# A change to a kernel

A Trainium2 kernel in raw Bass. Each change is traced through the code before it is run; then its result is given, and at the end why.

## The inputs

From the reference program:

~~~python
D_MODEL = 1024
BATCH = 1
SEQ = 256
DEPTH = 2
DEC_BATCH = 8
DEC_SEQ = 8
PAST_LEN = 2048
PAGE_SIZE = 128
D_MIX = 2 * D_MODEL
HG_WIDTH = D_MIX // 2
HG_KDIM = 128
HG_HEADS = HG_WIDTH // HG_KDIM
HG_VDIM = HG_WIDTH // HG_HEADS
HG_CHUNK = 32
LB_FLOOR = 1e-30
M_DINNER = D_MIX - HG_WIDTH
M_HEADDIM = 64
M_HEADS = M_DINNER // M_HEADDIM
M_DSTATE = 128
M_GROUPS = 2
CONV_W = 4
CONV_DIM = M_DINNER + 2 * M_GROUPS * M_DSTATE
M_CHUNK = 64
DT_MIN = 0.001
DT_MAX = 0.1
D_FF = 2816
EPS = 1e-6
PROJ_SIZES = (HG_HEADS * HG_KDIM, HG_HEADS * HG_KDIM, HG_HEADS * HG_VDIM, HG_HEADS * HG_VDIM, M_DINNER, CONV_DIM, M_HEADS)
D_PROJ = sum(PROJ_SIZES)
PROJ_SPLITS = tuple(int(s) for s in np.cumsum(PROJ_SIZES)[:-1])
kernel_name = "hymba_hgrn2_mamba2_macaron_step"
_drawn_inputs = setup_inputs
def setup_inputs(seed: int = 0) -> dict:
    key = jax.random.key(seed)
    ks = jax.random.split(key, 24)
    f32 = jnp.float32
    def nrm(k, shape, fan):
        return jax.random.normal(k, shape, f32) * (fan ** -0.5)
    def gauss(k, shape, s=1.0):
        return jax.random.normal(k, shape, f32) * s
    dt = jnp.exp(jax.random.uniform(ks[9], (DEPTH, M_HEADS), f32) * (math.log(DT_MAX) - math.log(DT_MIN)) + math.log(DT_MIN))
    return {
        "x_prompt": gauss(ks[0], (BATCH, SEQ, D_MODEL)),
        "x_sample": gauss(ks[1], (DEC_BATCH, DEC_SEQ, D_MODEL)),
        "state_hgrn": gauss(ks[2], (DEPTH, DEC_BATCH, HG_HEADS, HG_KDIM, HG_VDIM), 0.5),
        "state_ssm": gauss(ks[3], (DEPTH, DEC_BATCH, M_HEADS, M_HEADDIM, M_DSTATE), 0.5),
        "state_conv": gauss(ks[4], (DEPTH, DEC_BATCH, CONV_W - 1, CONV_DIM)),
        "w_in": nrm(ks[5], (DEPTH, D_MODEL, D_PROJ), D_MODEL),
        "hg_lb_logits": gauss(ks[6], (DEPTH, HG_HEADS * HG_KDIM)),
        "conv_w": nrm(ks[7], (DEPTH, CONV_W, CONV_DIM), CONV_W),
        "conv_b": gauss(ks[8], (DEPTH, CONV_DIM), 0.02),
        "dt_bias": dt + jnp.log(-jnp.expm1(-dt)),
        "a_log": jnp.log(jax.random.uniform(ks[10], (DEPTH, M_HEADS), f32, minval=1.0, maxval=16.0)),
        "d_skip": 1.0 + gauss(ks[11], (DEPTH, M_HEADS), 0.1),
        "hg_norm_w": 1.0 + gauss(ks[12], (DEPTH, HG_WIDTH), 0.05),
        "ssm_norm_w": 1.0 + gauss(ks[13], (DEPTH, M_DINNER), 0.05),
        "w_out": nrm(ks[14], (DEPTH, D_MIX, D_MODEL), D_MIX),
        "ffn1_w_gate": nrm(ks[15], (DEPTH, D_MODEL, D_FF), D_MODEL),
        "ffn1_w_up": nrm(ks[16], (DEPTH, D_MODEL, D_FF), D_MODEL),
        "ffn1_w_down": nrm(ks[17], (DEPTH, D_FF, D_MODEL), D_FF),
        "ffn2_w_gate": nrm(ks[18], (DEPTH, D_MODEL, D_FF), D_MODEL),
        "ffn2_w_up": nrm(ks[19], (DEPTH, D_MODEL, D_FF), D_MODEL),
        "ffn2_w_down": nrm(ks[20], (DEPTH, D_FF, D_MODEL), D_FF),
        "norm_gain": 1.0 + gauss(ks[21], (DEPTH, 6, D_MODEL), 0.05),
    }
def setup_inputs(seed=0):
    import zlib
    import numpy as np
    out = dict(_drawn_inputs(seed))
    spreads = {}
    factors = {}
    for name, (base, spread) in spreads.items():
        noise = np.random.default_rng([zlib.crc32(name.encode()), seed]).standard_normal(out[name].shape)
        drawn = base * np.exp(spread * noise) if base else spread * noise
        out[name] = __import__('jax').numpy.asarray(drawn.astype(out[name].dtype))
    for name, factor in factors.items():
        out[name] = (out[name] * factor).astype(out[name].dtype)
    return out
~~~

## The kernel

This version passes the check below. Parts that the changes do not touch are left out, as marked.

~~~python
from contextlib import ExitStack
import concourse.bass as bass
from concourse import mybir
F32 = mybir.dt.float32
F32R = mybir.dt.float32r
I32 = mybir.dt.int32
U8 = mybir.dt.uint8
ACT = mybir.ActivationFunctionType
ALU = mybir.AluOpType
ds = bass.ds
P = 128
LAYERS = 2
D = 1024
DT_ = D // P
SEQ = 256
NB, SL = 8, 8
NS = NB * SL
T = SEQ + NS
FF = 2816
FT = FF // P
KD = 128
HH_ = 8
HG = 4
MH, HD = 16, 64
PAIRS = MH // 2
CT = 12
CW = 4
PADP = CW - 1 + SEQ
PADS = CW - 1 + SL
XBW = PADP + NB * PADS
# ... lines 31 to 36 left out
UNIT = 2048
U_UP1 = 0
U_DOWN1 = U_UP1 + FT
U_IN = U_DOWN1 + FT // 2
U_OUT = U_IN + 26
U_UP2 = U_OUT + 8
U_DOWN2 = U_UP2 + FT
UNITS = U_DOWN2 + FT // 2
LEVELS = (1, 2, 4, 8, 16, 32, 64)
SLOT_HEADS = (2, 1, 1)
# ... lines 47 to 51 left out
TILES = ((0, 128), (128, 128), (256, 64))
TURNS = (0, 2, 1)
SPARE = ((0, 0, 192), (1, 192, 128))
ROWS = ((slice(0, 128), slice(0, 2)), (slice(0, 64), slice(2, 3)))
class Signal:
    def __init__(self, ctx, nc, name, per_layer, before=0):
        self.sem = ctx.enter_context(nc.semaphore(name))
        self.per_layer, self.before = per_layer, before
    def after(self, l, n):
        return l * self.per_layer + (n + self.before)
# ... lines 62 to 64 left out
def build(nc, a, o, ctx):
    base = (nc.sbuf_base + 31) // 32 * 32
    top = nc.sbuf_usable_end
    def place(name, shape, dtype, at):
        size = 4 if dtype in (F32, F32R, I32) else 1
        n = size
        for s in shape[1:]:
            n *= s
        assert at + n <= top, (name, at + n, top)
        return nc.alloc_sbuf_tensor_at(name, shape, dtype, offset=at), (at + n + 31) // 32 * 32
    at = base
    X, at = place("X", [P, DT_, T], F32, at)
    at_xh = at
    XH, at = place("XH", [P, DT_, T], F32R, at)
    at_xl = at
    XL, at = place("XL", [P, DT_, T], F32R, at)
    at_hh = at
    HH, at = place("HH", [P, FT, T], F32R, at)
    at_hl = at
    HL, at = place("HL", [P, FT, T], F32R, at)
    RAW, at = place("RAW", [P, 2, UNIT], F32, at)
    WH, at = place("WH", [P, 2, UNIT], F32R, at)
    WL, at = place("WL", [P, 2, UNIT], F32R, at)
    IDENT, at = place("IDENT", [P, P], F32, at)
    ONES, at = place("ONES", [P, P], F32, at)
    TRI, at = place("TRI", [P, P], F32, at)
    USTR, at = place("USTR", [P, P], F32, at)
    TRI8, at = place("TRI8", [NS, NS], F32, at)
# ... lines 93 to 98 stand in the diff
    EPST, at = place("EPST", [P, 1], F32, at)
    FREE, at = place("FREE", [P, 1], F32, at)
    FREEV, at = place("FREEV", [P, 1], F32, at)
    ROOT, at = place("ROOT", [P, T], F32, at)
    RINV, at = place("RINV", [P, T], F32, at)
    WDT, at = place("WDT", [P, DT_, MH], F32, at)
# ... lines 105 to 111 stand in the diff
    PROWB, e = place("PROWB", [48, LAYERS, P], F32, e)
    IT, e = place("IT", [P, P], I32, e)
# ... lines 114 to 119 left out
    FB, e = place("FB", [NS, 2, NB], F32, e)
# ... lines 121 to 132 left out
    PRE1, _ = place("PRE1", [P, HG, T], F32, at_hh + 8 * T * 4)
    KF1, _ = place("KF1", [P, HG, T], F32, at_hh + 12 * T * 4)
    QF1, _ = place("QF1", [P, HG, T], F32, at_hl + 8 * T * 4)
    VF1, _ = place("VF1", [P, HG, T], F32, at_hl + 12 * T * 4)
    GO1, _ = place("GO1", [P, HG, T], F32, at_hl + 4 * T * 4)
# ... lines 138 to 140 left out
    SQO, _ = place("SQO", [P, HG, T], F32, at_w)
    RTO, _ = place("RTO", [P, T], F32, at_w + HG * T * 4)
    VF0, e = place("VF0", [P, HG, T], F32, e)
    PROJ = ((PRE0, KF0, QF0, VF0, GO0), (PRE1, KF1, QF1, VF1, GO1))
# ... lines 145 to 157 left out
    at_acc = e
    ACC, e = place("ACC", [P, 2, 4, XBW], F32, e)
    XC, e = place("XC", [P, CT, T], F32, e)
    Z, _ = place("Z", [P, PAIRS, T], F32, at_hl + 8 * T * 4)
    at_dtx = e
    DTX, e = place("DTX", [P, 3, MH * HD], F32, e)
    BTOK, e = place("BTOK", [P, 3, 2 * P], F32, e)
    GM, em = place("GM", [P, 3, 2, P], F32, at_hh + tail + NB * KD * 4)
    assert em <= at_hl
# ... lines 167 to 173 stand in the diff
    CO, _ = place("CO", [27, CT * P], F32, at_hh + 8 * T * 4)
# ... lines 175 to 190 stand in the diff
    def gain(i, k):
        return PAR[:, C_GAIN + 8 * i + k:C_GAIN + 8 * i + k + 1]
    def col(c):
        return PAR[:, c:c + 1]
    def sig(name, per_layer=0, before=0):
        return Signal(ctx, nc, name, per_layer, before)
# ... lines 197 to 205 left out
    const_step = sig("const_step")
# ... lines 207 to 209 left out
    unit_done = sig("unit_done", UNITS, 2)
# ... lines 211 to 248 left out
    hs_stored = tuple(sig(f"hs_stored{s}", 2 * 16 * n, 16) for s, n in enumerate(SLOT_HEADS))
# ... lines 250 to 263 left out
    wdt_in = sig("wdt_in", 16)
    dtp_ready = sig("dtp_ready", 1)
# ... lines 266 to 272 stand in the diff
    pads_ready = sig("pads_ready", 3)
    xb_ready = sig("xb_ready", 12)
# ... lines 275 to 279 left out
    csturn_ready = sig("csturn_ready", 1)
    co_ready = sig("co_ready", 1)
    co_stored = sig("co_stored", 32)
    xturn_ready = sig("xturn_ready", 3)
    dtx_ready = sig("dtx_ready", 3)
# ... lines 285 to 297 stand in the diff
    hts_turned = sig("hts_turned", PAIRS)
    hts_ready = sig("hts_ready", PAIRS)
    y_ready = sig("y_ready", PAIRS)
    y2_ready = sig("y2_ready", PAIRS)
# ... lines 302 to 308 stand in the diff
    yz_ready = sig("yz_ready", 2)
    sqs_ready = sig("sqs_ready", 2)
# ... lines 311 to 313 left out
    ysn_ready = sig("ysn_ready", PAIRS)
# ... lines 315 to 320 left out
    def unit(u0, i=None, step=2):
        if i is None:
            return u0 % 2, u0, u0 // 2
        return u0 % 2, i * step + u0, i * (step // 2) + u0 // 2
    @block.sync
    def _(sp):
# ... lines 327 to 346 left out
        def fetch_columns(l, w, u, c0):
            slot, n, _ = u
            sp.wait_ge(lo_ready.sem, lo_ready.after(l, n) + (1 - 2))
            src = w[ds(l, 1), :, ds(c0, 256)].rearrange("o (k p) c -> p (o k) c", p=P)
            sp.dma_start(RAW[:, slot, :].rearrange("p (k c) -> p k c", c=256), src).then_inc(raw_landed[slot].sem, 16)
        def fetch_rows(l, w, u, r0):
            slot, n, _ = u
            sp.wait_ge(lo_ready.sem, lo_ready.after(l, n) + (1 - 2))
            src = w[ds(l, 1), ds(r0, 256), :].rearrange("o (k p) c -> p (o k) c", p=P)
            sp.dma_start(RAW[:, slot, :].rearrange("p (k c) -> p k c", c=D), src).then_inc(raw_landed[slot].sem, 16)
        def ffn(l, up, down, g, u_, d):
            for j in range(FT // 2):
                fetch_columns(l, a[g], unit(up, j), j * 256)
                fetch_columns(l, a[u_], unit(up + 1, j), j * 256)
            for j in range(5):
# ... lines 362 to 367 stand in the diff
                for c, c0 in enumerate((COL_F, COL_Q, COL_V, COL_GO)):
                    for s in range(2):
                        fetch_columns(l, a["w_in"], unit(U_IN + 2 * c + s, g, 8), g * 512 + (c0 + 256 * s))
            for first, n, c0 in ((U_IN + 16, 3, COL_X), (U_IN + 22, 2, COL_Z)):
# ... lines 372 to 380 stand in the diff
            dst = (o["y_prompt"][0][n * P:(n + 1) * P, :] if n < 2 else o["y_sample"].rearrange("b t d -> (b t) d"))
            sp.dma_start(dst, YROW[0:TILES[n][1], n, :]).then_inc(y_stored.sem, 16)
        sp.wait_ge(y_stored.sem, 48)
    @block.gpsimd
    def _(pool):
        nc.gpsimd.iota(IT[:], pattern=[[1, P]], base=0, channel_multiplier=0).then_inc(iota_done.sem, 1)
        nc.gpsimd.iota(IS[:], pattern=[[0, P]], base=0, channel_multiplier=1).then_inc(iota_done.sem, 1)
        nc.gpsimd.iota(IBK[:], pattern=[[-SL, NB]], base=0, channel_multiplier=1).then_inc(iota_done.sem, 1)
        def blocked(src, n):
            return (src.rearrange("p (o v) -> p o v", o=1).broadcast_to([NS, NB, n]),
                    BLK[:].rearrange("p (b o) -> p b o", o=1).broadcast_to([NS, NB, n]))
        def hgrn(l, g):
# ... lines 393 to 401 left out
            for h in range(HG):
# ... lines 403 to 413 left out
                nc.gpsimd.tensor_tensor(
# ... lines 415 to 420 stand in the diff
                                    ONES[:, 0:1].rearrange("p (a b) -> p a b", a=1).broadcast_to([P, CT, 3]),
                                    ALU.mult).then_inc(cs_ready.sem, 1)
# ... lines 423 to 429 stand in the diff
                pool.wait_ge(dtx_ready.sem, dtx_ready.after(l, j + 1))
                nc.gpsimd.tensor_tensor(
                    WX[0:tn, n, :].rearrange("p (h d) -> p h d", d=HD),
# ... lines 433 to 444 stand in the diff
                nc.gpsimd.tensor_tensor(SR[:, par], SG[:, par],
                                        RINV[:].rearrange("p (o t) -> p o t", o=1).broadcast_to([P, 2, T]),
# ... lines 447 to 458 left out
    def _(act):
        def copy(out, in_, scale=1.0):
            return nc.scalar.activation(out, in_, ACT.Copy, scale=scale)
# ... lines 462 to 469 left out
        for n, (t0, tn) in enumerate(TILES):
# ... lines 471 to 587 left out
        def hgrn(l, g):
# ... lines 589 to 633 left out
            if g == 1:
                act.wait_ge(hs_stored[2].sem, hs_stored[2].after(l, 16))
            copy(HH[:, 4 * g:4 * g + 4, :], SQO[:]).then_inc(ohh_ready.sem, 1)
        def softplus(l):
            for f in range(2):
                for r, n in ROWS:
                    if f == 0:
                        act.wait_ge(dt_step.sem, dt_step.after(l, 4))
                        nc.scalar.activation(DTW[r, 2, n], DTW[r, 1, n], ACT.Exp).then_inc(dt_exp.sem, 1)
# ... lines 643 to 658 stand in the diff
            conv_silu(l, 0)
# ... lines 660 to 663 left out
            gate(l, 3)
# ... lines 665 to 677 stand in the diff
                tn = TILES[n][1]
                act.wait_ge(xturn_ready.sem, xturn_ready.after(l, j + 1))
                copy(BTOK[0:tn, n, :], PS[0:tn, 5 if j == 1 else 2, 0:2 * P]).then_inc(btok_ready.sem, 1)
            act.wait_ge(ht1p_ready.sem, ht1p_ready.after(l, 1))
            copy(HT1[:].rearrange("p (g c) -> p g c", g=2), PS[:, 0:2, :]).then_inc(ht1_ready.sem, 1)
            act.wait_ge(csturn_ready.sem, csturn_ready.after(l, 1))
            copy(CO[:].rearrange("p (b c) -> p b c", b=3), PS[0:27, 5:8, :]).then_inc(co_ready.sem, 1)
# ... lines 685 to 710 stand in the diff
            split_hi(l, unit(U_OUT + 2))
            split_hi(l, unit(U_OUT + 3))
# ... lines 713 to 717 left out
            for c in range(4):
                act.wait_ge(ysn_ready.sem, ysn_ready.after(l, 2 * c + 2))
                copy(HH[:, 8 + 2 * c:10 + 2 * c, :], Z[:, 2 * c:2 * c + 2]).then_inc(yh_ready.sem, 1)
            for s in ms_stored + sp_stored:
                act.wait_ge(s.sem, s.after(l, s.per_layer))
# ... lines 723 to 749 left out
        for n, (t0, tn) in enumerate(TILES):
# ... lines 751 to 753 left out
    def _(dve):
        V = nc.vector
        def split_lo(l, u):
            slot, n, _ = u
# ... lines 758 to 778 left out
        dve.wait_ge(const_step.sem, 8)
        V.scalar_tensor_tensor(TRI8[:], FIX[0:NS, 0:NS], 8.0, TRI[0:NS, 0:NS], ALU.is_lt, ALU.mult).then_inc(const_step.sem, 1)
        V.scalar_tensor_tensor(USTR8[:], FIX[0:NS, 0:NS], 8.0, USTR[0:NS, 0:NS], ALU.is_lt, ALU.mult).then_inc(const_step.sem, 1)
        V.tensor_tensor(FIT[:], FIX[:], TRI[:], ALU.mult).then_inc(const_step.sem, 1)
        dve.wait_ge(const_step.sem, 11)
        for i in range(8):
            V.tensor_scalar(FGE[:, i], FIT[:], float(1 << i), None, ALU.is_ge).then_inc(const_step.sem, 1)
        dve.wait_ge(const_step.sem, 19)
        V.tensor_copy(MASK[:, 0], IDENT[:]).then_inc(const_step.sem, 1)
        V.tensor_tensor(MASK[:, 1:8], FGE[:, 0:7], FGE[:, 1:8], ALU.subtract).then_inc(const_step.sem, 1)
        V.tensor_scalar(FB[:, 0], IBK[:], 0.0, None, ALU.is_ge).then_inc(const_step.sem, 1)
        V.tensor_scalar(FB[:, 1], IBK[:], float(SL), None, ALU.is_ge).then_inc(const_step.sem, 1)
# ... lines 791 to 796 stand in the diff
        pa = PS[:, 6, 0:2 * NROW_A].rearrange("p (l c) -> p l c", l=2)
# ... lines 798 to 805 left out
        V.tensor_tensor(LBW[:, 3], LBW[:, 0], LBW[:, 2], ALU.subtract).then_inc(lb_step.sem, 1)
        V.tensor_tensor(LBW[:, 4], LBW[:, 1], LBW[:, 2], ALU.subtract).then_inc(lb_step.sem, 1)
# ... lines 808 to 850 left out
        def post_norm(l, i, last_unit, then=None):
# ... lines 852 to 859 left out
            def add(c):
# ... lines 861 to 912 left out
        def decays(l, g):
            pre, kf = PROJ[g][0:2]
            dve.wait_ge(fsig_ready.sem, fsig_ready.after(l, g * 4 + 4))
            for h in range(HG):
                w = [col(g * 4 + (b + h)) for b in (C_OML, C_LBF)]
                V.tensor_scalar(pre[:, h], pre[:, h], w[0], w[1], ALU.mult, ALU.add).then_inc(fk_ready.sem, 1)
                V.tensor_scalar(kf[:, h], kf[:, h], w[0], None, ALU.mult).then_inc(fk_ready.sem, 1)
# ... lines 920 to 928 left out
        def hgrn(l, g):
            PRE, KF, QF, _, GO = PROJ[g]
# ... lines 931 to 936 left out
            for i, m in enumerate(LEVELS, 1):
                w1, w2 = halves(W[:, i % 2], m)
                k1, _ = halves(KF[:], m)
                _, q2 = halves(QF[:], m)
                s1, _ = halves(SUF[:], m)
# ... lines 942 to 1004 left out
        def dt_rest(l):
            def step(k, f):
                dve.wait_ge(dt_step.sem, dt_step.after(l, 2 * k))
                for r, n in ROWS:
                    f(r, n).then_inc(dt_step.sem, 1)
# ... lines 1010 to 1014 left out
            step(6, lambda r, n: V.scalar_tensor_tensor(DTW[r, 3, n], DTW[r, 1, n], 0.0, DTW[r, 3, n], ALU.is_equal, ALU.add))
            step(7, lambda r, n: V.tensor_tensor(DTW[r, 3, n], DTW[r, 3, n], DTW[r, 2, n], ALU.mult))
            step(8, lambda r, n: V.scalar_tensor_tensor(DTT[r, n], DTW[r, 0, n], 0.0, DTW[r, 3, n], ALU.max, ALU.add))
# ... lines 1018 to 1042 stand in the diff
                b = 3 if j == 1 else 0
                V.tensor_tensor(DTX[0:tn, n, :].rearrange("p (h d) -> p h d", d=HD),
                                PS[0:tn, b:b + 2, :].rearrange("p b (h d) -> p (b h) d", d=HD),
                                DTT[0:tn, n, :].rearrange("p (h o) -> p h o", o=1).broadcast_to([tn, MH, HD]),
                                ALU.mult).then_inc(dtx_ready.sem, 1)
                dve.wait_ge(g_ready.sem, g_ready.after(l, j + 1))
                tri = TRI if n < 2 else TRI8
                V.tensor_tensor(GM[0:tn, n, :, 0:tn], PS[0:tn, 6 + j % 2, 0:2 * P].rearrange("p (g t) -> p g t", g=2)[:, :, 0:tn],
                                tri[:].rearrange("p (o t) -> p o t", o=1).broadcast_to([tn, 2, tn]), ALU.mult).then_inc(gm_ready.sem, 1)
# ... lines 1052 to 1087 stand in the diff
                V.tensor_tensor(Z[:, 4 * g:4 * g + 4], XC[:, 4 * g:4 * g + 4], Z[:, 4 * g:4 * g + 4], ALU.mult).then_inc(yz_ready.sem, 1)
            split_lo(l, unit(U_OUT + 2))
            split_lo(l, unit(U_OUT + 3))
# ... lines 1091 to 1095 left out
            for c in range(4):
                dve.wait_ge(yh_ready.sem, yh_ready.after(l, c + 1))
                V.tensor_tensor(HL[:, 8 + 2 * c:10 + 2 * c, :], Z[:, 2 * c:2 * c + 2], HH[:, 8 + 2 * c:10 + 2 * c, :].bitcast(F32),
                                ALU.subtract).then_inc(yl_ready.sem, 1)
# ... lines 1100 to 1129 left out
    def _(pe):
        pe.wait_ge(consts_done.sem, 1)
        pe.wait_ge(x_rows_in.sem, 32)
        for n, (t0, tn) in enumerate(TILES):
# ... lines 1134 to 1143 left out
        for _ in range(2):
# ... lines 1145 to 1150 left out
        def by_columns(l, u, banks, arriving=None):
            slot, n, _ = u
# ... lines 1153 to 1159 left out
        def by_rows(l, u, k, first=False, last_=False):
            slot, n, _ = u
# ... lines 1162 to 1168 left out
        def stat(l, n, sem, per_tile, bank=0):
# ... lines 1170 to 1204 left out
        def turn(src, n, bank, sem):
            t0, tn = TILES[n]
# ... lines 1207 to 1319 left out
        def mamba(l):
            for j in range(1, 4):
# ... lines 1322 to 1326 left out
                by_columns(l, unit(U_IN + 22 + j), (b, b + 1))
            pe.wait_ge(ohg_ready.sem, ohg_ready.after(l, 8))
# ... lines 1329 to 1360 stand in the diff
                    pe.wait_ge(gm_ready.sem, gm_ready.after(l, 1))
                for k in range(10):
                    c = (k % 4) * P
                    q = pe.transpose(PS[0:tn, (b + k // 4) if k < 8 else bb, c:c + P], XC[:, k, t0:t0 + tn], IDENT[:])
# ... lines 1365 to 1369 left out
            pe.wait_ge(wx_ready.sem, wx_ready.after(l, 1))
# ... lines 1371 to 1375 left out
            pe.wait_ge(btok_ready.sem, btok_ready.after(l, 3))
            pe.wait_ge(cs_ready.sem, cs_ready.after(l, 2))
            for c in range(CT):
                q = pe.transpose(PS[0:27, 5 + c // 4, (c % 4) * P:(c % 4 + 1) * P], CS[:, c, :], IDENT[:])
            q.then_inc(csturn_ready.sem, 1)
            pe.wait_ge(co_ready.sem, co_ready.after(l, 1))
            pe.wait_ge(wx_ready.sem, wx_ready.after(l, 3))
# ... lines 1383 to 1424 stand in the diff
            by_rows(l, unit(U_OUT + 1), 2)
            pe.wait_ge(sqs_ready.sem, sqs_ready.after(l, 2))
            for g in range(2):
                for b, t, n in SPARE:
                    for k in range(4):
                        q = pe.matmul(PS[:, b + 4 * g, T:T + n], ONES[:], SQS[:, 4 * g + k, t:t + n], start=False, stop=(k == 3),
# ... lines 1431 to 1475 left out
~~~

## The check

Each version is built for the chip and then run in the instruction-level simulator with its race detector on. The run must end, and the outputs must be finite and agree with the reference within bounds. A version can fail by a data race, a semaphore race, a deadlock, NaN or inf, wrong values, a read of memory that it has not written, or a refusal by the build. The simulator fills memory that was never written with NaN and refuses most reads of bytes that still belong to an earlier tile.

## Change 1, to the kernel above

~~~diff
--- before.py
+++ after.py
@@ -93,6 +93,7 @@
     USTR8, at = place("USTR8", [NS, NS], F32, at)
     MASK, at = place("MASK", [P, 8, P], U8, at)
     BLK, at = place("BLK", [NS, NB], F32, at)
+    BLK4, at = place("BLK4", [NS, NB // 2], F32, at)
     SEL, at = place("SEL", [P, HG, P], F32, at)
     PALL, at = place("PALL", [P, LAYERS, C_END], F32, at)
     PAR, at = place("PAR", [P, C_END], F32, at)
@@ -105,7 +106,8 @@
     DTT, at = place("DTT", [P, 3, MH], F32, at)
     DTW, at = place("DTW", [P, 5, 3, MH], F32, at)
     AT, at = place("AT", [P, 3, MH], F32, at)
-    REM, at = place("REM", [P, 3, MH], F32, at)
+    REM, at = place("REM", [P, 4, MH], F32, at)
+    CUMS, at = place("CUMS", [P, 3, MH], F32, at)
     arena = at
     XROW, e = place("XROW", [P, 3, D], F32, arena)
     PROWA, e = place("PROWA", [NROW_A, LAYERS, P], F32, e)
@@ -167,7 +169,9 @@
     CROW, ec = place("CROW", [NB * 3 * 4, CT * P // 4], F32, at_hh + tail + (NB + HG) * KD * 4)
     assert ec <= at_hl
     CS, e2 = place("CS", [P, CT, 27], F32, at_acc)
-    SIN2, _ = place("SIN2", [P, NB, KD], F32, at_acc)
+    SIN2, e6 = place("SIN2", [P, NB, KD], F32, at_acc)
+    WXB, e6 = place("WXB", [P, MH * HD], F32, e6)
+    assert e6 <= at_acc + 2 * 4 * XBW * 4
     SIN = (SIN0, SIN1, SIN2)
     HSIN2 = [place(f"HSIN2{g}", [P, NB, KD], F32, at_hh + (4, 12)[g] * T * 4)[0] for g in range(2)]
     HSIN = [(SIN0, SIN1, s) for s in HSIN2]
@@ -175,16 +179,15 @@
     WX, e3 = place("WX", [P, 3, MH * HD], F32, at_xb)
     HT1, e3 = place("HT1", [P, MH * HD], F32, e3)
     assert e3 <= at_xb + CT * XBW * 4
-    L1, e4 = place("L1", [P, 2, 2, P], F32, at_xh)
-    L1S, e4 = place("L1S", [NS, 2, NS], F32, e4)
-    ST, e4 = place("ST", [P, 2, 2, P], F32, e4)
-    STS, e4 = place("STS", [NS, 2, NS], F32, e4)
+    ST, e4 = place("ST", [P, 2, 2, 2, P], F32, at_xh)
+    STS, e4 = place("STS", [NS, 2, 2, NS], F32, e4)
     EC, e4 = place("EC", [P, 2, T], F32, e4)
     Y2, e4 = place("Y2", [P, T], F32, e4)
     SP, e4 = place("SP", [P, 2, P], F32, e4)
     assert e4 <= at_xl
     HTS, e5 = place("HTS", [P, NB, P], F32, at_xl)
-    BMK, e5 = place("BMK", [NS, NB, P], F32, e5)
+    BMK, e5 = place("BMK", [NS, NB // 2, P], F32, e5)
+    CUMT, e5 = place("CUMT", [32 + MH, T], F32, e5)
     assert e5 <= at_hh
     SQS, _ = place("SQS", [P, PAIRS, T], F32, at_xb)
     PS = ctx.enter_context(nc.psum_tensor("PS", [P, 8, 512], F32))
@@ -266,7 +269,8 @@
     dt_step = sig("dt_step", 20)
     dt_exp = sig("dt_exp", 4)
     remp_ready = sig("remp_ready", 1)
-    rem_ready = sig("rem_ready", 2)
+    rem_ready = sig("rem_ready", 3)
+    cum_ready = sig("cum_ready", 4)
     crow_in = sig("crow_in", 16)
     cturn_ready = sig("cturn_ready", 1)
     zeros_ready = sig("zeros_ready", 1)
@@ -285,13 +289,13 @@
     btok_ready = sig("btok_ready", 3)
     g_ready = sig("g_ready", 3)
     gm_ready = sig("gm_ready", 3)
-    wx_ready = sig("wx_ready", 3)
+    wx_ready = sig("wx_ready", 4)
     bmk_ready = sig("bmk_ready", 2)
     ht1p_ready = sig("ht1p_ready", 1)
     ht1_ready = sig("ht1_ready", 1)
-    l1_ready = sig("l1_ready", 2 * PAIRS)
+    span_ready = sig("span_ready", 2 * PAIRS)
     seg_ready = sig("seg_ready", PAIRS)
-    e_ready = sig("e_ready", 3 * PAIRS)
+    e_ready = sig("e_ready", 4 * PAIRS)
     st_ready = sig("st_ready", 2 * PAIRS)
     ms_in = tuple(sig(f"ms_in{s}", 16 * n) for s, n in enumerate((3, 3, 2)))
     ms_stored = tuple(sig(f"ms_stored{s}", 16 * n, 16) for s, n in enumerate((3, 3, 2)))
@@ -302,7 +306,7 @@
     ydone = sig("ydone", PAIRS)
     ystep = sig("ystep", 2 * PAIRS)
     supd_ready = sig("supd_ready", PAIRS)
-    spc_ready = sig("spc_ready", PAIRS)
+    sdecayed = sig("sdecayed", PAIRS)
     spn_ready = sig("spn_ready", PAIRS)
     ssm_new = sig("ssm_new", PAIRS)
     sp_stored = (sig("sp_stored0", 4 * 16, 16), sig("sp_stored1", 4 * 16, 16))
@@ -362,6 +366,18 @@
                 fetch_rows(l, a[d], unit(down, j), j * 512)
                 fetch_rows(l, a[d], unit(down + 1, j), j * 512 + 256)
             fetch_rows(l, a[d], unit(down + 10), 10 * 256)
+        def ssm_state_in(l, i):
+            sp.wait_ge(ms_stored[i % 3].sem, ms_stored[i % 3].after(l, i // 3 * 16))
+            sp.dma_start(SIN[i % 3][:],
+                         a["state_ssm"][ds(l, 1), :, 2 * i:2 * i + 2].rearrange("o b h p n -> (h p) (o b) n")
+                         ).then_inc(ms_in[i % 3].sem, 16)
+        def ssm_states_out(l, i):
+            sp.wait_ge(spn_ready.sem, spn_ready.after(l, i + 1))
+            sp.dma_start(o["ssm_prompt"][ds(l, 1), 0, 2 * i:2 * i + 2].rearrange("o h p n -> (o h p) n"),
+                         SP[:, i % 2, :]).then_inc(sp_stored[i % 2].sem, 16)
+            sp.wait_ge(ssm_new.sem, ssm_new.after(l, i + 1))
+            sp.dma_start(o["ssm_sample"][ds(l, 1), :, 2 * i:2 * i + 2].rearrange("o b h p n -> (h p) (o b) n"),
+                         SIN[i % 3][:]).then_inc(ms_stored[i % 3].sem, 16)
         for l in range(LAYERS):
             ffn(l, U_UP1, U_DOWN1, "ffn1_w_gate", "ffn1_w_up", "ffn1_w_down")
             for g in range(2):
@@ -372,9 +388,22 @@
                 for i in range(n):
                     for s in range(2):
                         fetch_columns(l, a["w_in"], unit(first + s, i), i * 512 + (c0 + 256 * s))
-            for i in range(4):
+            for s in hs_stored:
+                sp.wait_ge(s.sem, s.after(l, s.per_layer))
+            ssm_state_in(l, 0)
+            ssm_state_in(l, 1)
+            for i in range(2):
                 fetch_rows(l, a["w_out"], unit(U_OUT, i), i * 512)
                 fetch_rows(l, a["w_out"], unit(U_OUT + 1, i), i * 512 + 256)
+            sp.wait_ge(csturn_ready.sem, csturn_ready.after(l, 1))
+            ssm_state_in(l, 2)
+            for i in range(PAIRS):
+                ssm_states_out(l, i)
+                if i + 3 < PAIRS:
+                    ssm_state_in(l, i + 3)
+            for i in range(2):
+                fetch_rows(l, a["w_out"], unit(U_OUT + 4, i), i * 512 + 1024)
+                fetch_rows(l, a["w_out"], unit(U_OUT + 5, i), i * 512 + 1280)
             ffn(l, U_UP2, U_DOWN2, "ffn2_w_gate", "ffn2_w_up", "ffn2_w_down")
         for n in range(3):
             sp.wait_ge(yout_ready.sem, n + 1)
@@ -415,6 +444,10 @@
                     s[:], s[:],
                     PROJ[g][0][:, h, SEQ + SL - 1:T:SL].rearrange("p (b o) -> p b o", o=1).broadcast_to([P, NB, KD]),
                     ALU.mult).then_inc(decayed.sem, 1)
+        def blocked_keys(g):
+            nc.gpsimd.tensor_tensor(
+                BMK[:], BTOK[0:NS, 2, g * P:(g + 1) * P].rearrange("p (o v) -> p o v", o=1).broadcast_to([NS, NB // 2, P]),
+                BLK4[:].rearrange("p (b o) -> p b o", o=1).broadcast_to([NS, NB // 2, P]), ALU.mult).then_inc(bmk_ready.sem, 1)
         def mamba(l):
             pool.wait_ge(xc_ready.sem, xc_ready.after(l, 6))
             nc.gpsimd.tensor_tensor(CS[:, :, 0:3], XB[:, :, SEQ:PADP],
@@ -423,7 +456,7 @@
             nc.gpsimd.tensor_copy(
                 CS[:, :, 3:27].rearrange("p c (b j) -> p c b j", j=3),
                 XB[:, :, PADP:].rearrange("p c (b j) -> p c b j", j=PADS)[:, :, :, SL:]).then_inc(cs_ready.sem, 1)
-            pool.wait_ge(rem_ready.sem, rem_ready.after(l, 2))
+            pool.wait_ge(rem_ready.sem, rem_ready.after(l, 3))
             pool.wait_ge(cs_ready.sem, cs_ready.after(l, 2))
             for j, n in enumerate(TURNS):
                 tn = TILES[n][1]
@@ -433,12 +466,22 @@
                     DTX[0:tn, n, :].rearrange("p (h d) -> p h d", d=HD),
                     REM[0:tn, n, :].rearrange("p (h o) -> p h o", o=1).broadcast_to([tn, MH, HD]),
                     ALU.mult).then_inc(wx_ready.sem, 1)
-            for g in range(2):
-                pool.wait_ge(btok_ready.sem, btok_ready.after(l, 3))
-                if g:
+            nc.gpsimd.tensor_tensor(
+                WXB[:].rearrange("p (h d) -> p h d", d=HD), DTX[:, 0, :].rearrange("p (h d) -> p h d", d=HD),
+                REM[:, 3, :].rearrange("p (h o) -> p h o", o=1).broadcast_to([P, MH, HD]), ALU.mult).then_inc(wx_ready.sem, 1)
+            pool.wait_ge(btok_ready.sem, btok_ready.after(l, 3))
+            blocked_keys(0)
+            for i in range(PAIRS):
+                pool.wait_ge(hts_turned.sem, hts_turned.after(l, i + 1))
+                pool.wait_ge(e_ready.sem, e_ready.after(l, 4 * i + 4))
+                s = SIN[i % 3]
+                nc.gpsimd.tensor_tensor(
+                    s[:], s[:],
+                    EC[:, i % 2, SEQ + SL - 1:T:SL].rearrange("p (b o) -> p b o", o=1).broadcast_to([P, NB, P]),
+                    ALU.mult).then_inc(sdecayed.sem, 1)
+                if i == 3:
                     pool.wait_ge(supd_ready.sem, supd_ready.after(l, 4))
-                nc.gpsimd.tensor_tensor(BMK[:], *blocked(BTOK[0:NS, 2, g * P:(g + 1) * P], P),
-                                        ALU.mult).then_inc(bmk_ready.sem, 1)
+                    blocked_keys(1)
         def ffn(l, f):
             def pair(j, par):
                 pool.wait_ge(sg_ready.sem, sg_ready.after(l, j) + 1)
@@ -643,16 +686,7 @@
                     else:
                         act.wait_ge(dt_exp.sem, dt_exp.after(l, 2))
                         nc.scalar.activation(DTW[r, 3, n], DTW[r, 2, n], ACT.Ln, bias=1.0).then_inc(dt_exp.sem, 1)
-        def ssm_state_in(l, i):
-            act.wait_ge(ms_stored[i % 3].sem, ms_stored[i % 3].after(l, i // 3 * 16))
-            act.dma_start(SIN[i % 3][:],
-                          a["state_ssm"][ds(l, 1), :, 2 * i:2 * i + 2].rearrange("o b h p n -> (h p) (o b) n")
-                          ).then_inc(ms_in[i % 3].sem, 16)
         def mamba(l):
-            for s in hs_stored:
-                act.wait_ge(s.sem, s.after(l, s.per_layer))
-            ssm_state_in(l, 0)
-            ssm_state_in(l, 1)
             act.wait_ge(ohl_ready.sem, ohl_ready.after(l, 2))
             gate(l, 1)
             newest_tap(l, 1)
@@ -665,13 +699,24 @@
             act.wait_ge(remp_ready.sem, remp_ready.after(l, 1))
             for k, (r, n) in enumerate(ROWS):
                 nc.scalar.activation(REM[r, n], PS[r, 1, 0:48].rearrange("p (n h) -> p n h", h=MH)[:, n], ACT.Exp).then_inc(rem_ready.sem, 1)
+            nc.scalar.activation(REM[:, 3], PS[:, 1, 48:64], ACT.Exp).then_inc(rem_ready.sem, 1)
+            for r in (slice(0, MH), slice(32, 32 + MH)):
+                copy(CUMT[r, :], PS[r, 0, 0:T]).then_inc(cum_ready.sem, 1)
+            for r, n in ROWS:
+                copy(CUMS[r, n], PS[r, 1, 64:112].rearrange("p (n h) -> p n h", h=MH)[:, n]).then_inc(cum_ready.sem, 1)
             def decays(i):
-                act.wait_ge(seg_ready.sem, seg_ready.after(l, i + 1))
-                if i:
-                    act.wait_ge(y_ready.sem, y_ready.after(l, i))
-                nc.scalar.activation(ST[:].rearrange("p n h t -> p (n h t)"), PS[:, 4, :], ACT.Exp).then_inc(e_ready.sem, 1)
-                nc.scalar.activation(STS[:].rearrange("p h t -> p (h t)"), PS[0:NS, 5, 0:P], ACT.Exp).then_inc(e_ready.sem, 1)
-                nc.scalar.activation(EC[:, i % 2], PS[:, 5, P:P + T], ACT.Exp).then_inc(e_ready.sem, 1)
+                act.wait_ge(span_ready.sem, span_ready.after(l, 2 * i + 1))
+                nc.scalar.activation(ST[:, i % 2].rearrange("p n h t -> p (n h t)"), ST[:, i % 2].rearrange("p n h t -> p (n h t)"), ACT.Exp
+                                     ).then_inc(e_ready.sem, 1)
+                act.wait_ge(span_ready.sem, span_ready.after(l, 2 * i + 2))
+                nc.scalar.activation(STS[:, i % 2].rearrange("p h t -> p (h t)"), STS[:, i % 2].rearrange("p h t -> p (h t)"), ACT.Exp
+                                     ).then_inc(e_ready.sem, 1)
+                if i > 1:
+                    act.wait_ge(ystep.sem, ystep.after(l, 2 * i - 2))
+                    act.wait_ge(sdecayed.sem, sdecayed.after(l, i - 1))
+                for h in range(2):
+                    r = slice(HD * h, HD * h + HD)
+                    nc.scalar.activation(EC[r, i % 2], PS[r, 4 + h, 0:T], ACT.Exp).then_inc(e_ready.sem, 1)
             decays(0)
             conv_silu(l, 2)
             for j, n in enumerate(TURNS):
@@ -685,26 +730,13 @@
             act.wait_ge(co_ready.sem, co_ready.after(l, 1))
             act.dma_start(o["conv_prompt"][ds(l, 1), 0].rearrange("o j c -> (o j) c"), CO[0:3, :]).then_inc(co_stored.sem, 16)
             act.dma_start(o["conv_sample"][ds(l, 1)].rearrange("o b j c -> (o b j) c"), CO[3:27, :]).then_inc(co_stored.sem, 16)
-            ssm_state_in(l, 2)
-            def states_out(i):
-                act.wait_ge(spn_ready.sem, spn_ready.after(l, i + 1))
-                act.dma_start(o["ssm_prompt"][ds(l, 1), 0, 2 * i:2 * i + 2].rearrange("o h p n -> (o h p) n"),
-                              SP[:, i % 2, :]).then_inc(sp_stored[i % 2].sem, 16)
-                act.wait_ge(ssm_new.sem, ssm_new.after(l, i + 1))
-                act.dma_start(o["ssm_sample"][ds(l, 1), :, 2 * i:2 * i + 2].rearrange("o b h p n -> (h p) (o b) n"),
-                              SIN[i % 3][:]).then_inc(ms_stored[i % 3].sem, 16)
             for i in range(PAIRS):
+                if i + 1 < PAIRS:
+                    decays(i + 1)
                 act.wait_ge(hts_turned.sem, hts_turned.after(l, i + 1))
                 if i:
                     act.wait_ge(y2_ready.sem, y2_ready.after(l, i))
                 copy(HTS[:].rearrange("p (c b) n -> p c (b n)", c=2), PS[:, 6:8, :]).then_inc(hts_ready.sem, 1)
-                if i:
-                    states_out(i - 1)
-                if i + 1 < PAIRS:
-                    decays(i + 1)
-                if i and i + 2 < PAIRS:
-                    ssm_state_in(l, i + 2)
-            states_out(PAIRS - 1)
             for g in range(2):
                 act.wait_ge(yz_ready.sem, yz_ready.after(l, g + 1))
                 nc.scalar.activation(SQS[:, 4 * g:4 * g + 4], Z[:, 4 * g:4 * g + 4], ACT.Square).then_inc(sqs_ready.sem, 1)
@@ -791,6 +823,9 @@
         for h in range(HG):
             V.tensor_scalar(SEL[:, h], IS[:], 32.0 * h, None, ALU.is_equal).then_inc(const_step.sem, 1)
         dve.wait_ge(const_step.sem, 23 + HG)
+        for h in range(2):
+            r, c = slice(32 * h, 32 * h + 32), slice(4 * h, 4 * h + 4)
+            V.tensor_tensor(BLK4[r], FB[r, 0, c], FB[r, 1, c], ALU.subtract).then_inc(const_step.sem, 1)
         V.tensor_tensor(BLK[:], FB[:, 0], FB[:, 1], ALU.subtract).then_inc(consts_done.sem, 1)
         dve.wait_ge(params_in.sem, 16 * 12)
         dve.wait_ge(params_turned.sem, 1)
@@ -1018,25 +1053,25 @@
             step(9, lambda r, n: V.tensor_tensor(
                 AT[r, n], DTT[r, n],
                 PAR[r, C_A:C_A + MH].rearrange("p (o h) -> p o h", o=1).broadcast_to([r.stop, n.stop - n.start, MH]), ALU.mult))
-        def masked_a(l, i):
-            if i:
-                dve.wait_ge(seg_ready.sem, seg_ready.after(l, i))
-            V.tensor_tensor(L1[:], USTR[:].rearrange("p (n h s) -> p n h s", n=1, h=1).broadcast_to([P, 2, 2, P]),
-                            AT[:, 0:2, 2 * i:2 * i + 2].rearrange("p n (h o) -> p n h o", o=1).broadcast_to([P, 2, 2, P]),
-                            ALU.mult).then_inc(l1_ready.sem, 1)
-            V.tensor_tensor(L1S[:], USTR8[:].rearrange("p (h s) -> p h s", h=1).broadcast_to([NS, 2, NS]),
-                            AT[0:NS, 2, 2 * i:2 * i + 2].rearrange("p (h o) -> p h o", o=1).broadcast_to([NS, 2, NS]),
-                            ALU.mult).then_inc(l1_ready.sem, 1)
+        def spans(l, i):
+            dve.wait_ge(seg_ready.sem, seg_ready.after(l, i + 1))
+            if i == 0:
+                dve.wait_ge(cum_ready.sem, cum_ready.after(l, 4))
+            if i > 1:
+                dve.wait_ge(y_ready.sem, y_ready.after(l, i - 1))
+            for n, (t0, tn) in enumerate(TILES):
+                for h in range(2):
+                    q = V.tensor_scalar(ST[:, i % 2, n, h] if n < 2 else STS[:, i % 2, h], PS[0:tn, 4 + h, t0:t0 + tn],
+                                        CUMS[0:tn, n, 2 * i + h:2 * i + h + 1], 0.0, ALU.subtract, ALU.min)
+                if n:
+                    q.then_inc(span_ready.sem, 1)
         def mamba(l):
             split_lo(l, ahead(unit(U_IN + 23)))
             for q in (1, 2):
                 for j in range(3):
                     older_tap(l, q, j)
-                    if q == 2 and j == 0:
-                        dve.wait_ge(unit_done.sem, unit_done.after(l, U_IN + 26))
-                        dve.wait_ge(dt_step.sem, dt_step.after(l, 20))
-                        masked_a(l, 0)
                 split_lo(l, ahead(unit(U_IN + 23 + q)))
+            spans(l, 0)
             for j, n in enumerate(TURNS):
                 tn = TILES[n][1]
                 dve.wait_ge(xturn_ready.sem, xturn_ready.after(l, j + 1))
@@ -1052,36 +1087,33 @@
             dve.wait_ge(gm_ready.sem, gm_ready.after(l, 3))
             def weigh(i):
                 g = i // 4
-                dve.wait_ge(e_ready.sem, e_ready.after(l, 3 * i + 3))
-                V.tensor_tensor(ST[:], ST[:], GM[:, 0:2, g:g + 1, :].broadcast_to([P, 2, 2, P]), ALU.mult).then_inc(st_ready.sem, 1)
-                V.tensor_tensor(STS[:], STS[:], GM[0:NS, 2, g:g + 1, 0:NS].broadcast_to([NS, 2, NS]), ALU.mult).then_inc(st_ready.sem, 1)
+                dve.wait_ge(e_ready.sem, e_ready.after(l, 4 * i + 1))
+                s = ST[:, i % 2]
+                V.tensor_tensor(s, s, GM[:, 0:2, g:g + 1, :].broadcast_to([P, 2, 2, P]), ALU.mult).then_inc(st_ready.sem, 1)
+                dve.wait_ge(e_ready.sem, e_ready.after(l, 4 * i + 2))
+                s = STS[:, i % 2]
+                V.tensor_tensor(s, s, GM[0:NS, 2, g:g + 1, 0:NS].broadcast_to([NS, 2, NS]), ALU.mult).then_inc(st_ready.sem, 1)
             weigh(0)
-            masked_a(l, 1)
             for i in range(PAIRS):
+                if i + 1 < PAIRS:
+                    spans(l, i + 1)
                 dve.wait_ge(y_ready.sem, y_ready.after(l, i + 1))
                 V.scalar_tensor_tensor(XC[:, i], XC[:, i], col(C_DSK + i), PS[:, 0, 0:T], ALU.mult, ALU.add).then_inc(ystep.sem, 1)
                 dve.wait_ge(sp_stored[i % 2].sem, sp_stored[i % 2].after(l, i // 2 * 16))
-                V.tensor_copy(SP[:, i % 2], PS[:, 0, T:T + P]).then_inc(spc_ready.sem, 1)
-                if i + 2 < PAIRS:
-                    masked_a(l, i + 2)
+                V.tensor_copy(SP[:, i % 2], PS[:, 0, T:T + P]).then_inc(spn_ready.sem, 1)
                 if i + 1 < PAIRS:
                     weigh(i + 1)
                 dve.wait_ge(y2_ready.sem, y2_ready.after(l, i + 1))
+                dve.wait_ge(e_ready.sem, e_ready.after(l, 4 * i + 4))
                 if i:
                     dve.wait_ge(ydone.sem, ydone.after(l, i))
                 V.tensor_tensor(Y2[:, P:T], PS[:, 1, P:T], EC[:, i % 2, P:T], ALU.mult).then_inc(ystep.sem, 1)
-                dve.wait_ge(spc_ready.sem, spc_ready.after(l, i + 1))
-                V.scalar_tensor_tensor(SP[:, i % 2], SP[:, i % 2], EC[:, i % 2, SEQ - 1:SEQ], PS[:, 1, 0:P],
-                                       ALU.mult, ALU.add).then_inc(spn_ready.sem, 1)
+                dve.wait_ge(sdecayed.sem, sdecayed.after(l, i + 1))
+                dve.wait_ge(supd_ready.sem, supd_ready.after(l, i + 1))
+                s = SIN[i % 3][:].rearrange("p (c b) n -> p c (b n)", c=2)
+                V.tensor_tensor(s, s, PS[:, 2:4, :], ALU.add).then_inc(ssm_new.sem, 1)
                 dve.wait_ge(ystep.sem, ystep.after(l, 2 * i + 2))
                 V.tensor_tensor(XC[:, i, P:T], XC[:, i, P:T], Y2[:, P:T], ALU.add).then_inc(ydone.sem, 1)
-                dve.wait_ge(supd_ready.sem, supd_ready.after(l, i + 1))
-                s = SIN[i % 3]
-                for b in range(NB):
-                    e = SEQ + SL * b + SL - 1
-                    q = V.scalar_tensor_tensor(s[:, b], s[:, b], EC[:, i % 2, e:e + 1], PS[:, 2 + b // 4, (b % 4) * P:(b % 4 + 1) * P],
-                                               ALU.mult, ALU.add)
-                q.then_inc(ssm_new.sem, 1)
             dve.wait_ge(z_ready.sem, z_ready.after(l, 4))
             dve.wait_ge(ydone.sem, ydone.after(l, PAIRS))
             for g in range(2):
@@ -1329,32 +1361,36 @@
             pe.wait_ge(dt_step.sem, dt_step.after(l, 20))
             for n, (t0, tn) in enumerate(TILES):
                 u = USTR if n < 2 else USTR8
-                q = pe.matmul(PS[0:tn, 1, n * MH:(n + 1) * MH], u[:], AT[0:tn, n, :], start=True, stop=True)
+                pe.matmul(PS[0:tn, 1, n * MH:(n + 1) * MH], u[:], AT[0:tn, n, :], start=True, stop=True)
+            pe.matmul(PS[:, 1, 3 * MH:4 * MH], USTR[:], AT[:, 0, :], start=True, stop=False)
+            pe.matmul(PS[:, 1, 3 * MH:4 * MH], ONES[:], AT[:, 1, :], start=False, stop=True)
+            for n, (t0, tn) in enumerate(TILES):
+                tri = TRI if n < 2 else TRI8
+                pe.matmul(PS[0:tn, 1, (4 + n) * MH:(5 + n) * MH], tri[:], AT[0:tn, n, :], start=True, stop=True)
+                for r in range(2):
+                    q = pe.matmul(PS[32 * r:32 * r + MH, 0, t0:t0 + tn], AT[0:tn, n, :], tri[:], start=True, stop=True)
             q.then_inc(remp_ready.sem, 1)
-            def segment_sums(i):
-                pe.wait_ge(l1_ready.sem, l1_ready.after(l, 2 * i + 2))
+            def running_sums(i):
                 if i:
-                    pe.wait_ge(e_ready.sem, e_ready.after(l, 3 * i))
+                    pe.wait_ge(span_ready.sem, span_ready.after(l, 2 * i))
+                    pe.wait_ge(e_ready.sem, e_ready.after(l, 4 * i))
                 for h in range(2):
-                    for n in range(2):
-                        pe.matmul(PS[:, 4, (2 * n + h) * P:(2 * n + h + 1) * P], L1[:, n, h], TRI[:], start=True, stop=True)
-                    pe.matmul(PS[0:NS, 5, h * NS:(h + 1) * NS], L1S[:, h], TRI8[:], start=True, stop=True)
-                for n, (t0, tn) in enumerate(TILES):
-                    tri = TRI if n < 2 else TRI8
-                    for h in range(2):
-                        q = pe.matmul(PS[HD * h:HD * h + HD, 5, P + t0:P + t0 + tn],
-                                      AT[0:tn, n, 2 * i + h:2 * i + h + 1].broadcast_to([tn, HD]), tri[:], start=True, stop=True)
+                    r = slice(32 * h, 32 * h + MH)
+                    c = 32 * h + 2 * i + h
+                    q = pe.matmul(PS[:, 4 + h, 0:T], IDENT[r, c:c + 1].broadcast_to([MH, P]), CUMT[r, :], start=True, stop=True)
                 q.then_inc(seg_ready.sem, 1)
             pe.wait_ge(z_ready.sem, z_ready.after(l, 4))
-            segment_sums(0)
+            pe.wait_ge(cum_ready.sem, cum_ready.after(l, 4))
+            running_sums(0)
             pe.wait_ge(xc_ready.sem, xc_ready.after(l, 6))
             pe.wait_ge(z_ready.sem, z_ready.after(l, 4))
-            pe.wait_ge(rem_ready.sem, rem_ready.after(l, 2))
+            pe.wait_ge(rem_ready.sem, rem_ready.after(l, 3))
             for j, n in enumerate(TURNS):
                 t0, tn = TILES[n]
                 b, bb = (3, 5) if j == 1 else (0, 2)
-                if j == 0:
-                    pe.wait_ge(e_ready.sem, e_ready.after(l, 3))
+                if j == 1:
+                    pe.wait_ge(span_ready.sem, span_ready.after(l, 2))
+                    pe.wait_ge(e_ready.sem, e_ready.after(l, 4))
                 if j == 2:
                     pe.wait_ge(dtx_ready.sem, dtx_ready.after(l, 1))
                     pe.wait_ge(btok_ready.sem, btok_ready.after(l, 1))
@@ -1383,42 +1419,43 @@
             for i in range(PAIRS):
                 g = i // 4
                 cc = slice(i * P, (i + 1) * P)
-                pe.wait_ge(st_ready.sem, st_ready.after(l, 2 * i + 2))
+                if i + 1 < PAIRS:
+                    running_sums(i + 1)
                 if i:
-                    pe.wait_ge(spc_ready.sem, spc_ready.after(l, i))
+                    pe.wait_ge(spn_ready.sem, spn_ready.after(l, i))
                 else:
                     pe.wait_ge(ht1_ready.sem, ht1_ready.after(l, 1))
-                for h in range(2):
-                    for n, (t0, tn) in enumerate(TILES):
+                    pe.wait_ge(wx_ready.sem, wx_ready.after(l, 4))
+                pe.matmul(PS[:, 0, T:T + P], WXB[:, cc], BTOK[:, 0, g * P:(g + 1) * P], start=True, stop=False)
+                pe.matmul(PS[:, 0, T:T + P], WX[:, 1, cc], BTOK[:, 1, g * P:(g + 1) * P], start=False, stop=True)
+                pe.wait_ge(st_ready.sem, st_ready.after(l, 2 * i + 2))
+                for n, (t0, tn) in enumerate(TILES):
+                    for h in range(2):
                         c = (2 * i + h) * HD
-                        pe.matmul(PS[HD * h:HD * h + HD, 0, t0:t0 + tn], DTX[0:tn, n, c:c + HD],
-                                  ST[:, n, h] if n < 2 else STS[:, h], start=True, stop=True)
-                pe.matmul(PS[:, 0, T:T + P], WX[:, 0, cc], BTOK[:, 0, g * P:(g + 1) * P], start=True, stop=True
-                          ).then_inc(y_ready.sem, 1)
+                        q = pe.matmul(PS[HD * h:HD * h + HD, 0, t0:t0 + tn], DTX[0:tn, n, c:c + HD],
+                                      ST[:, i % 2, n, h] if n < 2 else STS[:, i % 2, h], start=True, stop=True)
+                q.then_inc(y_ready.sem, 1)
                 pe.wait_ge(ms_in[i % 3].sem, ms_in[i % 3].after(l, (i // 3 + 1) * 16))
                 if i:
                     pe.wait_ge(hts_ready.sem, hts_ready.after(l, i))
                 for b in range(NB):
                     q = pe.transpose(PS[:, 6 + b // 4, (b % 4) * P:(b % 4 + 1) * P], SIN[i % 3][:, b], IDENT[:])
                 q.then_inc(hts_turned.sem, 1)
-                if i + 1 < PAIRS:
-                    segment_sums(i + 1)
-                pe.wait_ge(hts_ready.sem, hts_ready.after(l, i + 1))
-                if i:
-                    pe.wait_ge(spn_ready.sem, spn_ready.after(l, i))
-                pe.matmul(PS[:, 1, P:SEQ], HT1[:, cc], XC[:, 10 + g, P:SEQ], start=True, stop=True)
-                for b in range(NB):
-                    t = SEQ + SL * b
-                    pe.matmul(PS[:, 1, t:t + SL], HTS[:, b], XC[:, 10 + g, t:t + SL], start=True, stop=True)
-                pe.matmul(PS[:, 1, 0:P], WX[:, 1, cc], BTOK[:, 1, g * P:(g + 1) * P], start=True, stop=True
-                          ).then_inc(y2_ready.sem, 1)
                 pe.wait_ge(bmk_ready.sem, bmk_ready.after(l, g + 1))
                 if i:
                     pe.wait_ge(ssm_new.sem, ssm_new.after(l, i))
                 for b in range(2):
-                    q = pe.matmul(PS[:, 2 + b, :], WX[0:NS, 2, cc], BMK[:, 4 * b:4 * b + 4, :].rearrange("p b n -> p (b n)"),
-                                  start=True, stop=True)
+                    r = slice(32 * b, 32 * b + 32)
+                    q = pe.matmul(PS[:, 2 + b, :], WX[r, 2, cc], BMK[r].rearrange("p b n -> p (b n)"), start=True, stop=True)
                 q.then_inc(supd_ready.sem, 1)
+                pe.wait_ge(hts_ready.sem, hts_ready.after(l, i + 1))
+                if i:
+                    pe.wait_ge(ystep.sem, ystep.after(l, 2 * i))
+                pe.matmul(PS[:, 1, P:SEQ], HT1[:, cc], XC[:, 10 + g, P:SEQ], start=True, stop=True)
+                for b in range(NB):
+                    t = SEQ + SL * b
+                    q = pe.matmul(PS[:, 1, t:t + SL], HTS[:, b], XC[:, 10 + g, t:t + SL], start=True, stop=True)
+                q.then_inc(y2_ready.sem, 1)
             pe.wait_ge(ohl_ready.sem, ohl_ready.after(l, 2))
             pe.wait_ge(ssm_new.sem, ssm_new.after(l, PAIRS))
             by_rows(l, unit(U_OUT), 0, first=True)
~~~

### Trace

1. Hunks in order.
- BLK4 [64,4], REM widened to four rows, and CUMS [128,3,16] are added.
- WXB is placed after SIN2 in the ACC bytes.
- L1/L1S go; ST and STS become double; BMK is halved; CUMT [48,320] enters the XL area.
- Semaphores: rem_ready 3, cum_ready 4, wx_ready 4, span_ready 16, e_ready 32; sdecayed replaces spc_ready.
- State DMAs move from the ACT queue to SP.
- Pool gains the WXB product, halved `blocked_keys` and the state decay.
- ACT gains copies to CUMT/CUMS and split EC exps on banks 4, 5.
- DVE: `spans` replaces `masked_a`; the SP and SIN updates become single ops.
- PE: new running sums (banks 0, 1, then 4, 5), one SP group, K=32 update matmuls.

2. Placement, in bytes. ACC has 2\*4\*347\*4 = 11104; SIN2 takes 0..4096 and WXB 4096..8192, so the assert holds. XH has 10240: ST 4096 + STS 1024 + EC 2560 + Y2 1280 + SP 1024 = 9984. XL: HTS 4096 + BMK 2048 + CUMT 1280 = 7424. The permanent growth is 32+64+192 = 288 bytes; the total is not printed, so it is not summed.

3. Is WXB written over live ACC or CS? CS ends at byte 1296. Pool waits `xc_ready.after(l, 6)` before its first CS write, and WXB comes later on that queue, after all conv outputs. SIN2 covers CS, and SP waits `csturn_ready` before `ssm_state_in(l, 2)`, so the transposes have read CS. Separate.

4. BLK4: for h=0 rows 0..31 take FB columns 0..3, for h=1 rows 32..63 take 4..7. FB is complete at const_step 19+4 = 23, below the 23+HG wait. Token row 8b+j belongs to batch b, so rows 0..31 hold batches 0..3. In the update, `r = slice(32 * b, 32 * b + 32)` gives K=32 and N=4\*128=512, batches 0..3 in bank 2 and 4..7 in bank 3. The two row tiles write different banks, which the PSUM page demands of different row tiles at the same time. Pool first reads BLK4 after `dtx_ready` and more, long after the DVE constants.

5. The algebra. TRI[s,t] is 1 for s<=t. CUMT[h,t] is sum AT[s,h]TRI[s,t] and CUMS[t,h] the same sum transposed. `spans` forms min(CUMT[t] - CUMS[s], 0) with s on partitions, which equals the old sum over s<u<=t wherever GM is nonzero. For t<s, or across the sample blocks, the clamp keeps exp at most 1 and GM zeroes it; nothing infinite arises. Cancellation costs rounding of the running sum, with sums of perhaps hundreds: about 1e-5 relative. The bound is not printed.

6. Selection: `c = 32 * h + 2 * i + h`, r = 32h..32h+15. i=0: c=0, then 33; i=3: 6, 39; i=7: 14, 47. All lie inside r, and IDENT[c,c] is the only one, so head 2i+h is chosen. CUMT rows 0..15 and 32..47 are exactly those copied; rows 16..31 are never read. Both operands start at partition 0 or 32, and the outputs go to banks 4 and 5.

7. `has_written`. The REM row 3 pair is `start=True, stop=False` then `start=False`, with no matmul between. Later starts in bank 1 clear bits only, not data. In bank 0, T..T+P, the WXB matmul and the WX[:,1] matmul are also adjacent, ahead of the ST group. REM[:,3] = exp(rest of tile 0 + all of tile 1), which is the old EC[SEQ-1] factor folded in. Correct value.

8. Can the new bank-0 write before remp_ready hit a reader? It happens before `z_ready` 4, after ohg_ready 8 and dt_step 20. The choice of `b` for the Z units is left out. The old code wrote bank 1 at the same point, and the units use pairs (b, b+1); whether 0 and 1 form a pair is not printed. This stays a small open risk. Afterward PE waits cum_ready 4 and rem_ready 3 before transposing into banks 0, 1.

9. Banks 4, 5 between DVE and ACT, since even two reads collide. span_ready rises after n=1 and n=2, h=1. ACT reads ST after 2i+1 (SBUF only), and reads PSUM for EC only after 2i+2, when all six span reads are done. `running_sums(i)` waits span_ready 2i and e_ready 4i: i=1 → 2, 4; i=7 → 14, 28. The j=1 transposes into 3, 4, 5 wait the same 2 and 4; j=0 uses 0, 1, 2 and 6. Before `running_sums(1)`, co_ready, btok_ready 3 and wx_ready 3 (hence dtx 3) clear banks 3 to 5. Ordered.

10. Reuse of ST and EC. `spans(i)` with i=2 waits y_ready 1, i=7 waits 6: the reads of pair i-2. EC of pair i waits ystep 2i-2 and sdecayed i-1: for i=2, values 2 and 1, both meaning pair 0 is done with slot 0. `weigh(i)` waits e_ready 4i+1 and 4i+2, and PE waits st_ready 2i+2. Y2 waits e_ready 4i+4.

11. States. Pool scales SIN after hts_turned i+1, so PE has read it and the DMA had landed; EC is complete at 4i+4. DVE adds banks 2:4 after sdecayed and supd i+1; shapes are [128,2,512] on both sides. PE rewrites those banks after ssm_new i. BMK is rewritten at i=3 after supd 4, and bmk 2 is awaited at i=4. SP copies wait sp_stored, and spn_ready now marks both the copy and, by the FIFO DVE, the preceding bank-0 read.

12. Does the loop deadlock? ACT puts decays(i+1) before the HTS copy of i. For i=1 it needs span_ready 5 or 6, ystep 2, sdecayed 1. Span 6 comes from DVE trip 1, after PE starts trip 1 with running_sums(2), which needs e_ready 8 = decays(1), done in ACT trip 0. ystep 2 needs y2_ready 1, which needs hts_ready 1 from ACT trip 0. At i=6, decays(7) needs ystep 12 and sdecayed 6, both trip 5. At i=7 there is no decays. Dependencies always point backward.

13. The SP queue. U_OUT..U_OUT+3 are fetched before the pair loop's state traffic; ACT and DVE need no unit past U_OUT+3 until after the pair loop. Units +4..+7 then get rows 1024, 1280, 1536, 1792. Input i+3 waits the store of i in the same slot: i=0 waits count 1 of slot 0, i=4 loads 7 into slot 1. No hgrn store is printed in SP's layer loop, so its hs_stored wait depends on earlier work on other queues; the issuing lines are left out.

14. Removed waits: the DVE wait on unit_done U_IN+26 guarded XH. `spans(0)` writes ST only after seg_ready, and PE issues that after every by_columns; PE matmuls complete in program order. CUMT over XL likewise follows remp_ready. The dt_step wait went with AT, which DVE no longer reads. SQS over WX/HT1 waits yz_ready, behind ydone 8, and PE's last WX and HT1 reads precede y2.

15. Weighing: no printed line breaks. What stays open is the unseen occupancy of bank 0 in step 8, the bound on cancellation in step 5, and the unsummed top of memory. The riskiest new access is the ACT read of banks 4, 5 beside DVE, closed by `act.wait_ge(span_ready.sem, span_ready.after(l, 2 * i + 2))`. The forecast is that the version passes.

Verdict before the run: it passes the check (chance of passing: 82 in 100).

### Result

The version passed the check. It also gave the right result on a Trainium2 chip.

## Why change 1 passed

A near version failed with a data race:

~~~text
PsumBankConflict: PSUM bank conflict (core 0): PE WRITE(PS) and the earlier Activation READ(PS) both use PSUM bank 1, partitions 0-31, and nothing orders them: the earlier instruction is Activation instruction #251 and engine PE is only synchronized with Activation instructions through #250.
Prior Instruction I-1441 : ACT Activation wait:S[sp_stored0]>=16 out=[dt.float32@SP_140_set:[[256, 128], [1, 128]]] in=[dt.float32@PS_set+512:[[4096, 128], [1, 128]], 0, 1, 0] func=ActivationFunctionType.Copy  update:S[spn_ready]++1
[cut]
~~~

From that version to this one (the hunks that bear on the fault; 2 others are left out):

~~~diff
--- before.py
+++ after.py
@@ -740,7 +738,4 @@
                     act.wait_ge(y2_ready.sem, y2_ready.after(l, i))
                 copy(HTS[:].rearrange("p (c b) n -> p c (b n)", c=2), PS[:, 6:8, :]).then_inc(hts_ready.sem, 1)
-                act.wait_ge(sfin_ready.sem, sfin_ready.after(l, i + 1))
-                act.wait_ge(sp_stored[i % 2].sem, sp_stored[i % 2].after(l, i // 2 * 16))
-                copy(SP[:, i % 2], PS[:, 1, 0:P]).then_inc(spn_ready.sem, 1)
             for g in range(2):
                 act.wait_ge(yz_ready.sem, yz_ready.after(l, g + 1))
@@ -1105,4 +1100,6 @@
                 dve.wait_ge(y_ready.sem, y_ready.after(l, i + 1))
                 V.scalar_tensor_tensor(XC[:, i], XC[:, i], col(C_DSK + i), PS[:, 0, 0:T], ALU.mult, ALU.add).then_inc(ystep.sem, 1)
+                dve.wait_ge(sp_stored[i % 2].sem, sp_stored[i % 2].after(l, i // 2 * 16))
+                V.tensor_copy(SP[:, i % 2], PS[:, 0, T:T + P]).then_inc(spn_ready.sem, 1)
                 if i + 1 < PAIRS:
                     weigh(i + 1)
@@ -1425,9 +1422,12 @@
                 if i + 1 < PAIRS:
                     running_sums(i + 1)
-                pe.wait_ge(st_ready.sem, st_ready.after(l, 2 * i + 2))
                 if i:
-                    pe.wait_ge(ystep.sem, ystep.after(l, 2 * i - 1))
+                    pe.wait_ge(spn_ready.sem, spn_ready.after(l, i))
                 else:
                     pe.wait_ge(ht1_ready.sem, ht1_ready.after(l, 1))
+                    pe.wait_ge(wx_ready.sem, wx_ready.after(l, 4))
+                pe.matmul(PS[:, 0, T:T + P], WXB[:, cc], BTOK[:, 0, g * P:(g + 1) * P], start=True, stop=False)
+                pe.matmul(PS[:, 0, T:T + P], WX[:, 1, cc], BTOK[:, 1, g * P:(g + 1) * P], start=False, stop=True)
+                pe.wait_ge(st_ready.sem, st_ready.after(l, 2 * i + 2))
                 for n, (t0, tn) in enumerate(TILES):
                     for h in range(2):
@@ -1442,11 +1442,4 @@
                     q = pe.transpose(PS[:, 6 + b // 4, (b % 4) * P:(b % 4 + 1) * P], SIN[i % 3][:, b], IDENT[:])
                 q.then_inc(hts_turned.sem, 1)
-                if i:
-                    pe.wait_ge(spn_ready.sem, spn_ready.after(l, i))
-                else:
-                    pe.wait_ge(wx_ready.sem, wx_ready.after(l, 4))
-                pe.matmul(PS[:, 1, 0:P], WXB[:, cc], BTOK[:, 0, g * P:(g + 1) * P], start=True, stop=False)
-                pe.matmul(PS[:, 1, 0:P], WX[:, 1, cc], BTOK[:, 1, g * P:(g + 1) * P], start=False, stop=True
-                          ).then_inc(sfin_ready.sem, 1)
                 pe.wait_ge(bmk_ready.sem, bmk_ready.after(l, g + 1))
                 if i:
~~~

The rule, from the PSUM page and the message: two engines may not touch one PSUM bank in the same partitions unless something orders them, even at disjoint columns.

The near version built the prompt state in bank 1. ACT copied HTS, adding to `hts_ready`, then ran `copy(SP[:, i % 2], PS[:, 1, 0:P])`. PE meanwhile waits `hts_ready.after(l, i + 1)` and writes `PS[:, 1, P:SEQ]`, which is also bank 1. That wait covers the HTS copy, likely #250, but not the following SP copy, #251. The printed wait `S[sp_stored0]>=16` fits pair 0 of layer 0. The PE instruction is cut, so the HT1 matmul is the likely partner.

Here the state goes to `PS[:, 0, T:T + P]`, ahead of the ST group that raises `y_ready`. DVE reads both bank 0 parts after `y_ready`, and PE returns to bank 0 only after `pe.wait_ge(spn_ready.sem, spn_ready.after(l, i))`. Bank 1 then holds only the y2 product, read by DVE after `y2_ready`; from the second pair PE waits `ystep.after(l, 2 * i)` before writing it again. In the kernel before the change the bank 1 state product was the last write before `y2_ready`, DVE read it, and `spn_ready` held the next write.

The trace in hindsight. The forecast was right. One detail of step 14 is false: SQS does not lie over HT1, because SQS takes 8\*320\*4 = 10240 bytes and WX alone takes 3\*1024\*4 = 12288 from the same start. The ordering that the step names still holds for WX. 

Step 11 came nearest to deciding it: it closes bank 0 through `spn_ready` and the DVE order, the arrangement that replaced the near version's fault. The trace never closed bank 1 between the Y2 read and the next pair's HT1 write; `ystep.after(l, 2 * i)` does. Its chosen riskiest access was banks 4 and 5, which are ordered.

Steps 8 and 13 rested on left-out lines: the bank of the Z units, the U_OUT splits and the hgrn stores. Step 5's size of the sums was a guess. The run found no conflict or deadlock, accepted the rounding, and the build accepted the space; the chip run also gave the right result.

To carry over. When a PSUM result moves to another bank or reader engine, list every later write to that whole bank and every later read of it by another engine, other columns included, and check that its wait covers the new read itself and not only an earlier instruction on the reader's queue.
